# A change to a kernel

A Trainium2 kernel in raw Bass. Each change is traced through the code before it is run; then its result is given, and at the end why.

## The inputs

From the reference program:

~~~python
D_MODEL = 1024
BATCH = 1
SEQ = 2048
DEPTH = 1
HEAD_DIM = 64
ATTN_WIDTH = D_MODEL // 2
N_HEADS = ATTN_WIDTH // HEAD_DIM
N_KV_HEADS = 2
KV_GROUP = N_HEADS // N_KV_HEADS
KV_WIDTH = N_KV_HEADS * HEAD_DIM
WINDOW = 128
ATTN_BLOCK = 128
ROPE_THETA = 10000.0
NEG_INF = -1e30
LRU_WIDTH = D_MODEL - ATTN_WIDTH
LRU_BLOCKS = 8
LRU_BLOCK_DIM = LRU_WIDTH // LRU_BLOCKS
CONV_WIDTH = 4
LRU_C = 8.0
MIX_WIDTH = ATTN_WIDTH + LRU_WIDTH
IN_WIDTH = ATTN_WIDTH + 2 * KV_WIDTH + 2 * LRU_WIDTH
N_EXPERTS = 64
TOP_K = 8
N_GROUPS = 8
TOPK_GROUPS = 4
D_EXPERT = D_MODEL // 4
ROUTED_SCALE = 2.5
MOE_BLOCK = 128
ALPHA = (2.0 * DEPTH) ** 0.25
BETA = (8.0 * DEPTH) ** -0.25
NORM_EPS = 1e-5
kernel_name = "hymba_swa_rglru_moe_deepnorm"
_drawn_inputs = setup_inputs
def setup_inputs(seed: int = 0) -> dict:
    key = jax.random.key(seed)
    ks = jax.random.split(key, 32)
    L = DEPTH
    f32 = jnp.float32
    def nrm(k, shape, scale):
        return jax.random.normal(k, shape, f32) * scale
    u = jax.random.uniform(ks[8], (L, LRU_WIDTH), f32, minval=0.9, maxval=0.999)
    s = u ** (1.0 / LRU_C)
    lam = jnp.log(s) - jnp.log1p(-s)
    return {
        "x": nrm(ks[0], (BATCH, SEQ, D_MODEL), 1.0),
        "w_in": nrm(ks[1], (L, D_MODEL, IN_WIDTH), D_MODEL ** -0.5),
        "conv_w": nrm(ks[2], (L, CONV_WIDTH, LRU_WIDTH), CONV_WIDTH ** -0.5),
        "conv_b": nrm(ks[3], (L, LRU_WIDTH), 0.02),
        "w_rg": nrm(ks[4], (L, LRU_BLOCKS, LRU_BLOCK_DIM, LRU_BLOCK_DIM), LRU_BLOCK_DIM ** -0.5),
        "b_rg": nrm(ks[5], (L, LRU_WIDTH), 0.02),
        "w_ig": nrm(ks[6], (L, LRU_BLOCKS, LRU_BLOCK_DIM, LRU_BLOCK_DIM), LRU_BLOCK_DIM ** -0.5),
        "b_ig": nrm(ks[7], (L, LRU_WIDTH), 0.02),
        "lam": lam,
        "sinks": nrm(ks[9], (L, N_HEADS), 0.5),
        "g_attn": 1.0 + nrm(ks[10], (L, ATTN_WIDTH), 0.02),
        "g_lru": 1.0 + nrm(ks[11], (L, LRU_WIDTH), 0.02),
        "w_out": nrm(ks[12], (L, MIX_WIDTH, D_MODEL), MIX_WIDTH ** -0.5 * BETA),
        "ln1_g": 1.0 + nrm(ks[13], (L, D_MODEL), 0.02),
        "ln1_b": nrm(ks[14], (L, D_MODEL), 0.02),
        "w_router": nrm(ks[15], (L, D_MODEL, N_EXPERTS), D_MODEL ** -0.5),
        "e_bias": nrm(ks[16], (L, N_EXPERTS), 0.01),
        "w_gate": nrm(ks[17], (L, N_EXPERTS, D_MODEL, D_EXPERT), D_MODEL ** -0.5),
        "w_up": nrm(ks[18], (L, N_EXPERTS, D_MODEL, D_EXPERT), D_MODEL ** -0.5),
        "w_down": nrm(ks[19], (L, N_EXPERTS, D_EXPERT, D_MODEL), D_EXPERT ** -0.5 * BETA),
        "ws_gate": nrm(ks[20], (L, D_MODEL, D_EXPERT), D_MODEL ** -0.5),
        "ws_up": nrm(ks[21], (L, D_MODEL, D_EXPERT), D_MODEL ** -0.5),
        "ws_down": nrm(ks[22], (L, D_EXPERT, D_MODEL), D_EXPERT ** -0.5 * BETA),
        "ln2_g": 1.0 + nrm(ks[23], (L, D_MODEL), 0.02),
        "ln2_b": nrm(ks[24], (L, D_MODEL), 0.02),
    }
def setup_inputs(seed=0):
    import zlib
    import numpy as np
    out = dict(_drawn_inputs(seed))
    spreads = {}
    factors = {'b_rg': 4.924, 'b_ig': 4.215, 'sinks': 4.88, 'ln2_g': 2.912, 'ln2_b': 2.849}
    for name, (base, spread) in spreads.items():
        noise = np.random.default_rng([zlib.crc32(name.encode()), seed]).standard_normal(out[name].shape)
        drawn = base * np.exp(spread * noise) if base else spread * noise
        out[name] = __import__('jax').numpy.asarray(drawn.astype(out[name].dtype))
    for name, factor in factors.items():
        out[name] = (out[name] * factor).astype(out[name].dtype)
    return out
~~~

## The kernel

This version passes the check below. Parts that the changes do not touch are left out, as marked.

~~~python
from contextlib import ExitStack
import numpy as np
import concourse.bass as bass
from concourse import mybir
P = 128
D = 1024
SEQ = 2048
TILES = SEQ // P
KC = D // P
HD = 64
HEADS = 8
KVH = 2
ATT = 512
LRU = 512
LC = LRU // P
TAPS = 4
IN_W = 1792
Q_COL, KV_COL, XR_COL, YG_COL = 0, 512, 768, 1280
GROUP = 4
GT = GROUP * P
GROUPS = TILES // GROUP
EXPERTS = 64
TOP_K = 8
EGROUPS = 8
EG_SIZE = EXPERTS // EGROUPS
TOPK_GROUPS = 4
FE = 256
ROUTED_SCALE = 2.5
BLOCKS = SEQ * TOP_K // P + EXPERTS
ROW_W = D + EXPERTS
ROWS = SEQ + P
ALPHA = 2.0 ** 0.25
EPS = 1e-5
NEG = -1e30
LRU_C = 8.0
W_SLOTS = 2
# ... lines 37 to 42 stand in the diff
WORDS = BLOCKS + AHEAD
NEXT_BIT, RANK_BIT, FIRST_BIT = 6, 12, 19
F = mybir.dt.float32
FR = mybir.dt.float32r
I32 = mybir.dt.int32
U32 = mybir.dt.uint32
ALU = mybir.AluOpType
ACT = mybir.ActivationFunctionType
AX = mybir.AxisListType
def carry_wait(eng, passed):
    eng.sem_inc(passed, 1)
class Bank:
    def __init__(self, ctx, nc, name, shape, sem):
        self.tile = ctx.enter_context(nc.psum_tensor(name, shape, F))
        self.full = sem(name + "_full")
        self.done = sem(name + "_done")
# ... lines 59 to 70 left out
def bcast(ap, axis, n):
    pairs = [list(x) for x in ap.ap]
    pairs.insert(axis, [0, n])
    return bass.AP(tensor=ap.tensor, offset=ap.offset, ap=pairs)
def wo_view(raw_gu):
    return raw_gu[:].rearrange("p s k n -> p (s k n)").rearrange("p (k n) -> p k n", n=D)
def mixed_view(raw_d, n):
    return raw_d[:, 0, n, :].rearrange("p (k n) -> p k n", k=KC)
def mixer(nc, x, w_in, conv_w, conv_b, w_rg, b_rg, w_ig, b_ig, lam, sinks, g_attn, g_lru,
          ident, ident_h, cos_h, sin_h, mask_h, maskf_h, split_d, mixed, ssa, ssl,
          w_out, raw_gu, raw_d, wo_hi, wo_lo, shared, early):
    wo_in, wohi_s, wolo_s, mixed_in = early
    spent = []
    with ExitStack() as ctx:
        def sb(name, shape, dt=F):
            return ctx.enter_context(nc.sbuf_tensor(name, shape, dt))
        def sem(name):
            spent.append(nc.alloc_semaphore(name=name))
# ... lines 89 to 101 left out
        rows = sb("rows", [(TAPS + 5) * LC, P])
# ... lines 103 to 106 left out
        sp = sb("sp", [P, 8, LC])
# ... lines 108 to 117 left out
        V = sb("V", [P, GROUP + 1, P])
# ... lines 119 to 122 left out
        mx, nm, ds, es, den, dtot, rden = (small[:, i, :] for i in range(7))
# ... lines 124 to 138 left out
        T = {name: Use(psT[k % 2]) for k, name in enumerate(names)}
# ... lines 140 to 166 left out
        def raw_pieces(b):
            c = b % LC
            if b < LC:
                return [(slice(4 * h, 4 * h + 4), raw_xr[h](slice(0, 4), c)) for h in range(2)]
            if c < 2:
                return [(slice(0, KC), raw_yg01[:, :, c * P:(c + 1) * P])]
            return [(slice(4 * h, 4 * h + 4), raw_yg23[h][:, :, (c - 2) * P:(c - 1) * P]) for h in range(2)]
# ... lines 174 to 224 left out
        def _(sp_):
# ... lines 226 to 242 left out
            def load_wo(q):
                dst = wo_view(raw_gu)[:, 2 * q:2 * q + 2, :]
                if q >= 2:
                    sp_.dma_start(dst, w_out[0, 2 * q * P:(2 * q + 2) * P, :].rearrange("(k p) n -> p k n", p=P)).then_inc(wo_in[q], 16)
                    return
                for j in range(KVH):
                    rows = w_out[0, j * ATT // KVH:(j + 1) * ATT // KVH, :].rearrange("(c d) n -> d c n", d=HD)
                    sp_.dma_start(dst[j * HD:(j + 1) * HD], rows[:, 2 * q:2 * q + 2, :]).then_inc(wo_in[q], 16)
# ... lines 251 to 258 left out
            for h, t_ in enumerate((RG, IG)):
# ... lines 260 to 314 left out
            for n in range(2):
                sp_.dma_start(mixed_view(raw_d, n), mixed[n]).then_inc(mixed_in[n], 16)
# ... lines 317 to 360 left out
        def _(act):
            with nc.allow_non_contiguous_dma("small constants"):
                act.dma_start(lamc, lam[0].rearrange("(c p) -> p c", p=P)).then_inc(ident_lam_in, 16)
                act.dma_start(rows[0:TAPS * LC, :], conv_w[0].rearrange("k (c p) -> (k c) p", p=P)).then_inc(rows_in, 16)
                for i, v in ((0, conv_b), (1, b_rg), (2, b_ig), (4, g_lru)):
                    at = (TAPS + i) * LC
                    act.dma_start(rows[at:at + LC, :], v[0].rearrange("(c p) -> c p", p=P)).then_inc(rows_in, 16)
                at = (TAPS + 3) * LC
                for j in range(KVH):
                    act.dma_start(rows[at:at + LC, j * HD:(j + 1) * HD],
# ... lines 371 to 408 left out
            def sigmoid(name, dst, bias, c, g):
# ... lines 410 to 415 left out
                nc.scalar.activation(dst[:, c, :], u.tile[:], ACT.Sigmoid, bias=bias[:, c:c + 1]).then_inc(u.bank.done, 1)
# ... lines 417 to 451 left out
            def exps(i):
                act.wait_ge(ds_s, i + 1)
                nc.scalar.activation(es, ds, ACT.Exp)
# ... lines 455 to 550 left out
            for c in range(KC):
                act.wait_ge(wo_in[c // 2], 32 if c < 4 else 16)
                nc.scalar.activation(wo_hi[:, c, :], wo_view(raw_gu)[:, c, :], ACT.Copy).then_inc(wohi_s, 1)
            square_o(TILES - 1)
        @block.vector
        def _(dve):
            def low_x(t, g):
                u = T["x", t, g]
                dve.wait_ge(xhi_s, GROUP * g + t + 1)
                at = slice(t * P, (t + 1) * P)
                nc.vector.tensor_tensor(xT[1][:, :, at], u.tile[:], xT[0][:, :, at], ALU.subtract).then_inc(u.bank.done, 1)
# ... lines 562 to 566 left out
            def low_qkv():
                for n in range(4):
                    raw, cols = (raw_q, slice(0, KV_COL)) if n < 2 else (raw_kv, slice(KV_COL, XR_COL))
                    ks = slice(4 * (n % 2), 4 * (n % 2) + 4)
# ... lines 571 to 623 left out
            def gate(c, g):
# ... lines 625 to 630 left out
            def rope_part(part, i):
# ... lines 632 to 642 left out
                last = nc.vector.tensor_tensor(r1[:, :, 1, :], v[:, :, 0, :], s1, ALU.mult)
                if part:
                    if i % GROUP == GROUP - 1:
                        nc.vector.tensor_copy(V[:, 0, :], u.tile[:, P:2 * P])
                    last = nc.vector.tensor_copy(V[:, i % GROUP + 1, :], u.tile[:, P:2 * P])
                last.then_inc(u.bank.done, 1)
# ... lines 649 to 665 left out
            def scores_max(i):
# ... lines 667 to 674 left out
                nc.vector.tensor_tensor(ds, nm, nsink[:], ALU.subtract).then_inc(ds_s, 1)
# ... lines 676 to 706 left out
            for g in range(GROUPS):
# ... lines 708 to 776 left out
                if g < GROUPS - 1:
                    for c in range(LC):
                        gate(c, g)
            scan(GROUPS - 1, range(2, LC))
            divide(TILES - 1)
            for c in range(LC):
                gate(c, GROUPS - 1)
# ... lines 784 to 788 left out
            for c in range(WO_EARLY):
                dve.wait_ge(wohi_s, c + 1)
                nc.vector.tensor_tensor(wo_lo[:, c, :], wo_view(raw_gu)[:, c, :], wo_hi[:, c, :],
# ... lines 792 to 794 left out
        def _(pe):
# ... lines 796 to 822 left out
            def qkv(i):
                t = i % GROUP
                for name, col, n, pieces in (("q", Q_COL, ATT, 2), ("kv", KV_COL, 2 * P, 4)):
# ... lines 826 to 829 left out
                    for p, (w, x_, k) in enumerate(passes):
# ... lines 831 to 921 left out
            def turn_rows():
# ... lines 923 to 926 left out
                nc.tensor.transpose(u.tile[:, 0, 0:n], rows[:], ident[0:n, 0:n]).then_inc(u.bank.full, 1)
# ... lines 928 to 964 left out
class Step:
    def __init__(self, turn, k):
        self.n, self.turn, self.slot = turn * 2 + k, turn + k // 2, k % 2
    def next(self):
        return Step(self.turn, 1) if self.slot == 0 else Step(self.turn, 2)
    def wait(self, eng, sem, behind=0, per=1, of=None):
        eng.wait_ge(sem, (self.n + 1 - behind) * per + ((of - per) if of else 0))
# ... lines 972 to 974 left out
    def wait_slot(self, eng, sems, behind=0, per=1):
        eng.wait_ge(sems[self.slot], (self.turn + 1 - behind) * per)
def nothing(s):
    pass
def two_deep(eng, steps, head, tail):
# ... lines 980 to 992 left out
    last = steps // 2 - 1
    both(Step(last, 1), Step(last, 0))
    for f in tails:
        f(Step(last, 1))
def loads_ahead(eng, steps, load, store, last_store=None):
    load(Step(0, 0))
    with eng.Fori(0, steps // 2 - 2) as i:
        for k in range(2):
            load(Step(i, k + 1))
            store(Step(i, k))
    turn = steps // 2 - 2
    load(Step(turn, 1))
    for n in range(4):
        (store if n < 2 or last_store is None else last_store)(Step(turn, n))
def output_and_route(nc, passed, x, w_out, ln1_g, ln1_b, w_router, e_bias, ident, before_h, mixed, ssa, ssl,
                     htab, hT_d, mask, cum, raw_gu, raw_d, wo_hi, wo_lo, early, prefetch, row_out, hT_out, wt_out, acc, kept_out, spent, ahead, load_consts):
    wohi_s, wolo_s, mixed_in = early[1:]
    s_hi, s_lo, psG, psA, shared_in, hi_s, lo_s, first_in, gu_s = ahead
    HALF = KC // 2
    used_up = []
    routes = [(t, 2) for t in range(0, TILES, 2)]
    with ExitStack() as ctx:
        def sb(name, shape, dt=F):
            return ctx.enter_context(nc.sbuf_tensor(name, shape, dt))
        def ps(name, shape):
            return ctx.enter_context(nc.psum_tensor(name, shape, F))
        def sem(name):
            used_up.append(nc.alloc_semaphore(name=name))
            return used_up[-1]
        wo = wo_view(raw_gu)
        wr = sb("wrouter", [P, KC, EXPERTS])
        before = sb("before", [P, EGROUPS, EGROUPS])
# ... lines 1025 to 1030 left out
        mT = [mixed_view(raw_d, i) for i in range(2)]
# ... lines 1032 to 1162 left out
        def _(act):
# ... lines 1164 to 1187 left out
            def split_high(c):
                if c == 0:
                    act.wait_ge(shared_in, 16 * 3)
                nc.scalar.activation(s_hi[:, 2 * c:2 * c + 2, :], raw_gu[:, 1, 2 * c:2 * c + 2, :], ACT.Copy).then_inc(hi_s, 1)
# ... lines 1192 to 1214 left out
        def _(dve):
# ... lines 1216 to 1257 left out
            def group_scores(r):
# ... lines 1259 to 1263 left out
                for i in range(w):
                    at = slice(i * EGROUPS, (i + 1) * EGROUPS)
                    last = nc.vector.tensor_tensor(sel[:, at, :, :], bcast(s[:, at, :], 2, 2), bcast(b, 2, 2), ALU.add)
                link(last)
                first = sel[:, 0:G, 0, :]
                partner = bass.AP(tensor=first.tensor, offset=first.offset + 1,
# ... lines 1270 to 1281 left out
            def allowed(r):
# ... lines 1283 to 1288 left out
                for i in range(w):
                    last = nc.vector.max(top[:, i, :], msel[:, i, :])
                link(last)
                for i in range(w):
                    last = nc.vector.match_replace(out=rep[:, i, :], in_to_replace=top[:, i, :], in_values=msel[:, i, :],
                                                   imm_value=4 * NEG)
                link(last)
# ... lines 1296 to 1308 left out
            def split_low(c):
                dve.wait_ge(hi_s, c + 1)
                nc.vector.tensor_tensor(s_lo[:, 2 * c:2 * c + 2, :], raw_gu[:, 1, 2 * c:2 * c + 2, :], s_hi[:, 2 * c:2 * c + 2, :],
# ... lines 1312 to 1352 left out
        def _(pe):
            passes = ((mT_hi, wo_hi), (mT_hi, wo_lo), (mT_lo, wo_hi))
            def half(n, acc, k0, hf):
                for part, (left, right) in enumerate(passes):
# ... lines 1357 to 1371 left out
            def first_tile():
                pe.wait_ge(mhi_s, 1)
                for part, (left, right) in enumerate(passes):
# ... lines 1375 to 1429 left out
def place_and_share(nc, ident, consts, place_in, mask, cum, dpf, dbf, table, n_turns, idx, xg, gi, gi_s, x_in,
                    shared_in, raw_gu, raw_d, htab, hT_d, acc, prefetch_first, prefetch_second, row_out, hT_out, wt_out, kept_out, acc_out, spent, ahead, first_weights):
    s_hi, s_lo, psG, psO, _, _, _, _, gu_s = ahead
    trif, iota, token, blockno = consts
    hT, hT_hi, hT_lo, away, split, guhi_s, gulo_s, loaded = first_weights
# ... lines 1435 to 1437 left out
    with ExitStack() as ctx:
        def sb(name, shape, dt=F):
            return ctx.enter_context(nc.sbuf_tensor(name, shape, dt))
        def ps(name, shape):
            return ctx.enter_context(nc.psum_tensor(name, shape, F))
        def sem(name):
            return ctx.enter_context(nc.semaphore(name))
# ... lines 1445 to 1472 left out
        be = sb("be", [P, 4, 2])
# ... lines 1474 to 1518 left out
        d_pieces = [(raw_d[:, 1, c, :], s_d[:, 0, c, :], s_d[:, 1, c, :]) for c in range(FE // P)]
        PIECES = len(d_pieces)
        block = ctx.enter_context(nc.Block())
        halves = (slice(0, KC // 2), slice(KC // 2, KC))
# ... lines 1523 to 1566 left out
        def _(pool):
# ... lines 1568 to 1577 left out
            for k in range(2):
                nc.gpsimd.tensor_copy(gi[k][:], idx[:, k:k + 1]).then_inc(gi_s, 1)
                pool.wait_ge(gi_s, k + 1)
                nc.gpsimd.indirect_dma_start(out=xg[k][:], out_offset=None, in_=htab,
                                             in_offset=bass.IndirectOffsetOnAxis(ap=gi[k][:, 0:1], axis=0)).then_inc(x_in[k], 16)
        @block.scalar
        def _(act):
# ... lines 1585 to 1600 left out
            def places(n):
                if compared(n):
                    act.wait_ge(away_s, n // 3 + 1)
                else:
# ... lines 1605 to 1609 left out
                    for k in range(TOP_K):
                        last = nc.scalar.activation(away[n % 2][:, k, :], iota[:, 0:P], ACT.Abs, scale=-1.0, bias=dpf[:, n, k:k + 1])
                    last.then_inc(abs_s, 1)
# ... lines 1613 to 1616 left out
                    nc.scalar.activation(OP[n % RING][:], away[n % 2][:], ACT.Relu, scale=token[:, n:n + 1]).then_inc(hotp_s, 1)
                else:
                    nc.scalar.activation(OP[n % RING][:], away[n % 2][:], ACT.Relu, scale=token[:, TILES + n:TILES + n + 1],
                                         bias=token[:, n:n + 1]).then_inc(hotp_s, 1)
            high(2)
            for k in range(2):
                act.wait_ge(wt_out[k], 16 * TILES // 4)
            silu(0)
            for raw, hi, lo in d_pieces:
                nc.scalar.activation(hi, raw, ACT.Copy).then_inc(shared_hi_s, 1)
            for n in range(EARLY):
                if n + 1 < EARLY:
                    silu(n + 1)
                high_HT(n)
                if n + 3 < EARLY:
                    high(n + 3)
# ... lines 1633 to 1640 stand in the diff
                for t in dispatched(n):
                    places(t)
                if n == EARLY - 3:
                    for t in dispatched(n + 1):
                        places(t)
        @block.vector
        def _(dve):
            done = [0]
            def link(ins):
                done[0] += 1
                ins.then_inc(seq, 1)
                dve.wait_ge(seq, done[0])
            def low(n):
                dve.wait_ge(hThi_s, n - DONE + 1)
                nc.vector.tensor_tensor(hT_lo[n % 2][:], hT[n % 2][:], hT_hi[n % 2][:], ALU.subtract).then_inc(hTlo_s, 1)
            def product(n):
# ... lines 1657 to 1683 left out
            def positions():
# ... lines 1685 to 1688 left out
                for n in range(TILES):
                    last = nc.vector.max(d8[:, n, :], dm[:, n, :])
                link(last)
# ... lines 1692 to 1729 left out
            def codes():
# ... lines 1731 to 1733 left out
                at = be[:, 0, :]
                for q, bit in ((1, RANK_BIT), (2, NEXT_BIT)):
                    link(nc.vector.scalar_tensor_tensor(out=be[:, 0, :], in0=be[:, q, :], scalar=float(1 << bit), in1=at,
                                                        op0=ALU.mult, op1=ALU.add))
                nc.vector.scalar_tensor_tensor(out=code[:], in0=be[:, 3, :], scalar=float(1 << FIRST_BIT), in1=at,
# ... lines 1739 to 1746 left out
            def split_low(pieces, first):
                for n, (raw, hi, lo) in enumerate(pieces):
# ... lines 1749 to 1770 left out
            for n in range(EARLY):
# ... lines 1772 to 1780 left out
                if n == EARLY - 2:
                    indices()
                    dve.wait_ge(guhi_s, 1)
                    nc.vector.tensor_tensor(split[:, 1, halves[0], :], raw_gu[:, 0, halves[0], :], split[:, 0, halves[0], :],
# ... lines 1785 to 1798 left out
        def _(pe):
            pe.wait_ge(cast_s, 3)
            nc.tensor.matmul(psC[:, 0:EXPERTS], ones[:], cumb[:, TILES, :], start=True, stop=True).then_inc(count_s, 1)
            def row_ranks():
                pe.wait_ge(tri_s, 1)
                for hf in range(2):
                    t8 = slice(hf * 8, hf * 8 + 8)
# ... lines 1806 to 1839 left out
            def down(n):
# ... lines 1841 to 1846 left out
                for hf in range(2):
                    for part, (left, right) in enumerate(((HT_hi, 0), (HT_hi, 1), (HT_lo, 0))):
# ... lines 1849 to 1856 left out
                for j in range(2):
                    nc.tensor.matmul(psC[0:1, j * P:(j + 1) * P], code[:, j:j + 1], ident[:], start=True, stop=True).then_inc(row_s, 1)
            row_ranks()
            turn_H(0)
            gate_up(2, (0, 1, 2))
            down(0)
            for n in range(1, EARLY):
                turn_H(n)
                if n + 2 < EARLY:
                    gate_up(n + 2, (0,))
                    down(n)
                    gate_up(n + 2, (1, 2))
                for t in dispatched(n):
                    dispatch(t)
                if n == EARLY - 2:
                    nc.tensor.matmul(psD[:, 0:BLOCKS], zr[:, 0:P], zr[:], start=False, stop=True, skip_group_check=True).then_inc(disp_s, 1)
# ... lines 1873 to 1881 stand in the diff
        def sb(name, shape, dt=F):
            return ctx.enter_context(nc.sbuf_tensor(name, shape, dt))
        def ps(name, shape):
            return ctx.enter_context(nc.psum_tensor(name, shape, F))
        def sem(name):
            return ctx.enter_context(nc.semaphore(name))
        HALF = KC // 2
        gu_hi, gu_lo = gu[:, :, 0], gu[:, :, 1]
        sb("gap5", [P, 112])
        d_hi = sb("d_hi", [P, 2, FE // P, D], FR)
        d_lo = sb("d_lo", [P, 2, FE // P, D], FR)
        xT_hi = [sb(f"xT_hi{i}", [P, KC, P], FR) for i in range(2)]
        xT_lo = [sb(f"xT_lo{i}", [P, KC, P], FR) for i in range(2)]
        sg = sb("sg5", [P, FE])
        H = [sb(f"H5_{i}", [P, FE]) for i in range(2)]
        HT_hi = sb("HT_hi", [P, FE // P, P], FR)
# ... lines 1898 to 1903 left out
        gate_in, up_in, down_in = loaded
# ... lines 1905 to 1920 left out
        def load(eng, ap, high):
            _, v = nc.values_load_multi_w_load_instructions(
                ap, engines=[eng.engine], min_val=0, max_val=high,
                skip_runtime_bounds_check_because="the tables hold block counts and expert numbers clamped on the chip")
# ... lines 1925 to 1927 left out
        class Entry:
            def __init__(self, word):
                self.word = word
            def expert(self):
# ... lines 1932 to 1936 left out
            def slot(self):
# ... lines 1938 to 1940 left out
        def entries(eng, first, n):
            ap = table[0:1, first:first + n] if isinstance(first, int) else table[0:1, bass.ds(first, n)]
            return [Entry(v) for v in load(eng, ap, (1 << FIRST_BIT + 1) - 1)]
        GU_SPLITS = 2
        def parts(raw, slot):
            def piece(t, at, k):
                return t[:, bass.ds(at, 1) if not isinstance(at, int) else slice(at, at + 1), k, :].rearrange("p a k n -> p (a k) n")
            for t, hi, lo, k in ((wgu, gu_hi, gu_lo, slice(0, HALF)), (wgu, gu_hi, gu_lo, slice(HALF, KC)),
                                 (wd, d_hi, d_lo, slice(0, FE // P))):
                yield piece(t, raw, k), piece(hi, slot, k), piece(lo, slot, k)
        def when_first(eng, entry, body):
            with eng.If(entry.first() > 0):
                body()
            with eng.Else():
                eng.sem_inc(passed, 1)
        def steps(i):
            for n in range(TURN):
                s = Step(i * (TURN // 2) + n // 2, n % 2)
                yield n, s, n % 2
        def turns(eng, body):
            nt = eng.value_load(n_turns[0:1, 0:1], min_val=0, max_val=BLOCKS // TURN)
            with eng.Fori(0, BLOCKS // TURN // BUNCH) as j:
                with eng.If(j * BUNCH < nt):
                    with eng.Fori(0, BUNCH) as q:
                        i = j * BUNCH + q
                        with eng.If(i < nt):
                            body(i)
                        with eng.Else():
                            eng.sem_inc(passed, 1)
                with eng.Else():
                    eng.sem_inc(passed, 1)
            return nt
        @block.sync
        def _(sp):
            with sp.Fori(0, EXPERTS // W_SLOTS - 1) as i:
# ... lines 1976 to 1981 stand in the diff
                            sp.wait_ge(dlo_s, before)
# ... lines 1983 to 1991 stand in the diff
                carry_wait(sp, passed)
# ... lines 1993 to 2000 stand in the diff
                nc.gpsimd.tensor_copy(gi[slot][:], idx[:, bass.ds(b, 1)] if not isinstance(b, int) else idx[:, b:b + 1]).then_inc(gi_s, 1)
                pool.wait_ge(gi_s, nth)
                carry_wait(pool, passed)
                nc.gpsimd.indirect_dma_start(out=xg[slot][:], out_offset=None, in_=htab,
                                             in_offset=bass.IndirectOffsetOnAxis(ap=gi[slot][:, 0:1], axis=0)).then_inc(x_in[slot], 16)
            for b in range(2, AHEAD):
                pool.wait_ge(turned[1], b - 1)
                pool.wait_ge(pairw_s, b - 1)
                gather(b, b % 2, b + 1)
            for k in range(2):
                pool.wait_ge(acc_out[k], 16 * EARLY // 2)
            def body(i):
                for n, s, k in steps(i):
                    pool.wait_ge(turned[1], s.n + 3)
                    pool.wait_ge(pairw_s, s.n + 3)
                    carry_wait(pool, passed)
                    gather(s.n + AHEAD, k, s.n + AHEAD + 1)
                    nc.gpsimd.tensor_copy(si[k][:], idx[:, bass.ds(s.n, 1)]).then_inc(si_s, 1)
# ... lines 2019 to 2021 left out
                    pool.wait_ge(added[1 - k], (s.turn + k) * 16)
                    carry_wait(pool, passed)
                    nc.gpsimd.indirect_dma_start(out=acc, out_offset=bass.IndirectOffsetOnAxis(ap=si[k][:, 0:1], axis=0),
                                                 in_=y[k][:], in_offset=None, compute_op=ALU.add).then_inc(added[k], 16)
            nt = turns(pool, body)
            for k in range(2):
                pool.wait_ge(x_in[k], nt * (16 * TURN // 2) + 16 * AHEAD // 2)
            carry_wait(pool, passed)
        @block.scalar
        def _(act):
            def evac_x(nth, slot):
                for h in range(2):
                    act.wait_ge(turned[h], nth)
                    nc.scalar.activation(xT_hi[slot][:, h * HALF:(h + 1) * HALF, :], psX[h][:], ACT.Copy).then_inc(xhi_s[h], 1)
            def high(src, dst, done):
# ... lines 2037 to 2056 stand in the diff
                    high(src, hi, dhi_s)
            def silu(nth, slot, products):
                act.wait_ge(gu_s, nth)
                if products is not None:
                    act.wait_ge(H_s, products)
                nc.scalar.activation(sg[:], psG[slot][:, 0:FE], ACT.Silu).then_inc(silu_s, 1)
            high(*pieces[2][0:2], dhi_s)
            when_first(act, block0, lambda: split_gate_up(block0, None))
            silu(1, 0, None)
            evac_x(2, 1)
            when_first(act, block0, lambda: split_down(block0, None))
            when_first(act, block1, lambda: split_gate_up(block1, 1))
            def body(i):
                nexts = entries(act, i * TURN + 1, TURN + 1)
                for n, s, k in steps(i):
                    s.wait(act, HTps_s)
# ... lines 2073 to 2082 left out
        def _(dve):
            def evac_x(h, nth, slot):
                dve.wait_ge(xhi_s[h], nth)
                at = slice(h * HALF, (h + 1) * HALF)
                nc.vector.tensor_tensor(xT_lo[slot][:, at, :], psX[h][:], xT_hi[slot][:, at, :], ALU.subtract).then_inc(xlo_s[h], 1)
            def low(n, src, hi, dst):
                nc.vector.tensor_tensor(dst, src, hi, ALU.subtract).then_inc(dlo_s if n == 2 else gulo_s, 1)
            block0, block1 = entries(dve, 0, 2)
            pieces = list(parts(0, 1))
            def split_first(n):
                dve.wait_ge(*((dhi_s, 1) if n == 2 else (guhi_s, n + 1)))
                carry_wait(dve, passed)
                low(n, *pieces[n])
            def split(entry, n):
                raw = within(entry.next() & 1, 0, 1)
                src, hi, lo = list(parts(raw, 1 - entry.slot()))[n]
# ... lines 2099 to 2102 left out
                carry_wait(dve, passed)
                low(n, src, hi, lo)
            def pair_weight(entry, slot, gathered):
                dve.wait_ge(x_in[slot], gathered * 16)
                carry_wait(dve, passed)
                nc.vector.tensor_copy(pairw[slot][:], xg[slot][:, bass.ds(entry.expert() + D, 1)]).then_inc(pairw_s, 1)
            def product(nth, slot):
# ... lines 2110 to 2113 left out
                nc.vector.scalar_tensor_tensor(out=H[slot][:], in0=psG[slot][:, FE:2 * FE], scalar=pairw[slot][:],
# ... lines 2115 to 2148 left out
        def _(pe):
            def turn_x(slot, half):
                for c in range(HALF):
                    m = nc.tensor.transpose(psX[half][:, c, :], xg[slot][:, (half * HALF + c) * P:(half * HALF + c + 1) * P], ident[:])
                m.then_inc(turned[half], 1)
            def gate_up_high(nth, slot, entry):
# ... lines 2155 to 2159 left out
                w = entry.slot()
                carry_wait(pe, passed)
                for n, right in enumerate((gu_hi, gu_lo)):
                    for c in range(KC):
                        nc.tensor.matmul(psG[slot][:], xT_hi[slot][:, c, :],
                                         right[:, bass.ds(w, 1), c, :].rearrange("p a n -> p (a n)"),
                                         start=(n == 0 and c == 0), stop=False)
            def gate_up_low(nth, slot, entry):
                for h in range(2):
                    pe.wait_ge(xlo_s[h], nth)
                w = entry.slot()
                carry_wait(pe, passed)
                for c in range(KC):
                    m = nc.tensor.matmul(psG[slot][:], xT_lo[slot][:, c, :],
                                         gu_hi[:, bass.ds(w, 1), c, :].rearrange("p a n -> p (a n)"),
                                         start=False, stop=(c == KC - 1))
                m.then_inc(gu_s, 1)
            def turn_H(slot):
                for c in range(2):
                    m = nc.tensor.transpose(psH[:, c * P:(c + 1) * P], H[slot][:, c * P:(c + 1) * P], ident[:])
# ... lines 2180 to 2196 left out
            def body(i):
                words = entries(pe, i * TURN, TURN + 2)
                for n, s, k in steps(i):
                    w, r = words[n].slot(), words[n].rank()
# ... lines 2201 to 2204 left out
                    carry_wait(pe, passed)
                    s.wait(pe, HThi_s)
                    carry_wait(pe, passed)
                    for h in range(2):
                        for part, (left, right) in enumerate(((HT_hi, d_hi), (HT_hi, d_lo), (HT_lo, d_hi))):
                            if h == 0 and part == 2:
                                s.wait(pe, HTlo_s)
                                carry_wait(pe, passed)
                            for c in range(2):
                                m = nc.tensor.matmul(psY[:, h, :], left[:, c, :],
                                                     right[:, bass.ds(w, 1), c, h * 512:(h + 1) * 512].rearrange("p a n -> p (a n)"),
# ... lines 2216 to 2220 left out
                    carry_wait(pe, passed)
                    turn_H(1 - k)
                    pe.wait_ge(x_in[1 - k], (s.turn + k + 2) * 16 )
                    carry_wait(pe, passed)
# ... lines 2225 to 2229 left out
def late_view(raw_gu, raw_d, i):
    if i < 4:
        return raw_gu[:, 1, 2 * i:2 * i + 2, :].rearrange("p a b -> p (a b)").rearrange("p (k n) -> p k n", k=KC)
    return raw_d[:, 1, i - 4, :].rearrange("p (k n) -> p k n", k=KC)
def share_and_norm(nc, passed, ident, ln2_g, ln2_b, hT_d, acc, out, raw_gu, raw_d, shared_in, hT_in, n_turns, added):
    LATE = TILES - EARLY
    with ExitStack() as ctx:
        def sb(name, shape, dt=F):
            return ctx.enter_context(nc.sbuf_tensor(name, shape, dt))
        def ps(name, shape):
            return ctx.enter_context(nc.psum_tensor(name, shape, F))
        def sem(name):
            return ctx.enter_context(nc.semaphore(name))
        s_gu = sb("s_gu6", [P, 2, KC, 2 * FE], FR)
        s_d = sb("s_d6", [P, 2, FE // P, D], FR)
        hT = [late_view(raw_gu, raw_d, i) for i in range(HT_AHEAD)]
# ... lines 2246 to 2298 left out
        gu_pieces = [(raw_gu[:, 0, 2 * c:2 * c + 2, :], s_gu[:, 0, 2 * c:2 * c + 2, :], s_gu[:, 1, 2 * c:2 * c + 2, :]) for c in range(KC // 2)]
        d_pieces = [(raw_d[:, 0, c, :], s_d[:, 0, c, :], s_d[:, 1, c, :]) for c in range(FE // P)]
# ... lines 2301 to 2316 left out
        def _(sp):
# ... lines 2318 to 2329 left out
            for k in range(2):
                sp.wait_ge(added[k], nt * (16 * TURN // 2))
                carry_wait(sp, passed)
# ... lines 2333 to 2344 left out
        def _(pool):
# ... lines 2346 to 2355 left out
            def at(t):
                return slice(t, t + 1)
            def factors(t):
                link(nc.gpsimd.tensor_tensor(rstd[:, at(t)], ve[:, at(t)], nhalf[:], ALU.pow))
                nc.gpsimd.tensor_tensor(nmr[:, at(t)], nmean[:, at(t)], rstd[:, at(t)], ALU.mult).then_inc(factor_s, 1)
            def own_factors(t):
                pool.wait_ge(stat_s, 3 * own.index(t) + 3)
                nc.gpsimd.tensor_scalar(nmean[:, at(t)], mv[:, t, 0:1], -1.0, None, ALU.mult)
                link(nc.gpsimd.tensor_scalar(ve[:, at(t)], mv[:, t, 1:2], EPS, None, ALU.add))
                factors(t)
            def mean(t):
                pool.wait_ge(total_s, other.index(t) + 1)
                nc.gpsimd.tensor_scalar(nmean[:, at(t)], total[:, at(t)], -1.0 / D, None, ALU.mult).then_inc(nmean_s, 1)
            def other_factors(t):
                pool.wait_ge(square_s, other.index(t) + 1)
                pool.wait_ge(nmean_s, other.index(t) + 1)
                link(nc.gpsimd.tensor_scalar(ve[:, at(t)], square[:, at(t)], 1.0 / D, EPS, ALU.mult, ALU.add))
                factors(t)
            def last_factor(t):
                pool.wait_ge(stat_s, 3 * own.index(t) + 3)
                link(nc.gpsimd.tensor_scalar(ve[:, at(t)], mv[:, t, 1:2], EPS, None, ALU.add))
                nc.gpsimd.tensor_tensor(rstd[:, at(t)], ve[:, at(t)], nhalf[:], ALU.pow).then_inc(last_s, 1)
# ... lines 2378 to 2453 left out
        def _(dve):
            def split_low(pieces, first):
                for n, (raw, hi, lo) in enumerate(pieces):
# ... lines 2457 to 2534 left out
        def _(pe):
# ... lines 2536 to 2563 left out
            def down(n):
# ... lines 2565 to 2570 left out
                for hf in range(2):
                    for part, (left, right) in enumerate(((HT_hi, 0), (HT_hi, 1), (HT_lo, 0))):
# ... lines 2573 to 2581 left out
            for n in range(EARLY, TILES):
# ... lines 2583 to 2585 left out
                down(n)
                if n + 2 < TILES:
                    gate_up(n + 2, (1, 2))
def decoder_layer(nc, x, w_in, conv_w, conv_b, w_rg, b_rg, w_ig, b_ig, lam, sinks, g_attn, g_lru, w_out,
                  ln1_g, ln1_b, w_router, e_bias, w_gate, w_up, w_down, ws_gate, ws_up, ws_down, ln2_g, ln2_b,
# ... lines 2591 to 2596 left out
    with ExitStack() as ctx:
        def sb(name, shape, dt=F):
            return ctx.enter_context(nc.sbuf_tensor(name, shape, dt))
# ... lines 2600 to 2605 left out
        passed = ctx.enter_context(nc.semaphore("passed"))
        with ExitStack() as under:
            def sbu(name, shape, dt, side):
                return under.enter_context(nc.sbuf_tensor(name, shape, dt, side=side))
            wqkv_hi = sbu("wqkv_hi", [P, KC, XR_COL], FR, "left")
            IG = sbu("IG", [P, LC, GT], F, "left")
            wring = [sbu(f"wring{i}", [P, 2, KC, P], FR, "left") for i in range(2)]
            sbu("gap_right", [P, 96], F, "right")
            A = sbu("A", [P, LC, GT], F, "right")
            wqkv_lo = sbu("wqkv_lo", [P, KC, XR_COL], FR, "right")
            xT = [sbu(f"xT_{n}", [P, KC, GT], FR, "right") for n in ("hi", "lo")]
        shared = ([wqkv_hi, wqkv_lo], wring, xT, IG, A)
        with ExitStack() as under:
            raw_gu_lo = sbu("raw_gu_lo", [P, W_SLOTS, KC, 2 * FE], FR, "left")
        raw_gu = sb("raw_gu", [P, W_SLOTS, KC, 2 * FE])
        raw_d = sb("raw_d", [P, W_SLOTS, FE // P, D])
        early = ([ctx.enter_context(nc.semaphore(f"wo_in{i}")) for i in range(KC // 2)],
                 ctx.enter_context(nc.semaphore("wohi_s")), ctx.enter_context(nc.semaphore("wolo_s")),
                 [ctx.enter_context(nc.semaphore(f"mixed_in{i}")) for i in range(2)])
        out_weights = ExitStack()
        out_weights.enter_context(nc.sbuf_tensor("gap_wo", [P, 96], F, side="right"))
        wo_hi, wo_lo = (out_weights.enter_context(nc.sbuf_tensor(n, [P, KC, D], FR, side="right")) for n in ("wo_hi", "wo_lo"))
        spent = mixer(nc, x, w_in, conv_w, conv_b, w_rg, b_rg, w_ig, b_ig, lam, sinks, g_attn, g_lru,
              ident, ident_h, cos_h, sin_h, mask_h, maskf_h, split_d, mixed, ssa, ssl,
              w_out, raw_gu, raw_d, wo_hi, wo_lo, shared, early)
        loaded = [ctx.enter_context(nc.semaphore(n)) for n in ("gate_in", "up_in", "down_in")]
        shared_in = ctx.enter_context(nc.semaphore("shared_in"))
        hT_in = [ctx.enter_context(nc.semaphore(f"hT6_in{i}")) for i in range(HT_AHEAD)]
        kept_out = [ctx.enter_context(nc.semaphore(f"kept_out{i}")) for i in range(2)]
        added = [ctx.enter_context(nc.semaphore(f"added{i}")) for i in range(2)]
        row_out = [ctx.enter_context(nc.semaphore(f"row_out{i}")) for i in range(2)]
        hT_out = [ctx.enter_context(nc.semaphore(f"hT_out{i}")) for i in range(2)]
        wt_out = [ctx.enter_context(nc.semaphore(f"wt_out{i}")) for i in range(2)]
        shared_hi_s = ctx.enter_context(nc.semaphore("ahead_hi_s"))
        shared_lo_s = ctx.enter_context(nc.semaphore("ahead_lo_s"))
        first_in = [ctx.enter_context(nc.semaphore(f"first_in{i}")) for i in range(2)]
        shared_gu_s = ctx.enter_context(nc.semaphore("shared_gu_s"))
        def prefetch_shared(eng):
            load_expert(eng, *(w.unsqueeze(1) for w in (ws_gate, ws_up, ws_down)), 0, 1, raw_gu, raw_d, [shared_in] * 3)
        def prefetch_shared_again(eng):
            load_expert(eng, *(w.unsqueeze(1) for w in (ws_gate, ws_up, ws_down)), 0, 0, raw_gu, raw_d, [shared_in] * 3)
        def prefetch_hT(eng):
# ... lines 2648 to 2658 stand in the diff
            def sbr(name, shape):
                return routing.enter_context(nc.sbuf_tensor(name, shape, F))
            s_hi = routing.enter_context(nc.sbuf_tensor("s_hi", [P, KC, 2 * FE], FR))
            mask = sbr("mask", [P, TILES, EXPERTS])
            cum = sbr("cum", [P, TILES + 1, EXPERTS])
            dpf = sbr("dpf", [P, TILES, TOP_K])
            dbf = sbr("dbf", [P, TILES, TOP_K])
            consts = (sbr("trif", [P, P]), sbr("iota", [P, BLOCKS]), sbr("token", [P, 2 * TILES]), sbr("blockno", [P, 2]))
            psG0 = routing.enter_context(nc.psum_tensor("psG0", [P, 2 * FE], F))
            psO = routing.enter_context(nc.psum_tensor("psO", [P, 2, 512], F))
            ahead = (s_hi, raw_gu_lo[:, 1], [psG0[:], psO[:, 0, :]], psO, shared_in, shared_hi_s, shared_lo_s, first_in, shared_gu_s)
            def load_consts(eng):
                trif, iota, token, blockno = consts
                eng.dma_start(trif[:], tri_h[:, 0, :]).then_inc(place_in, 16)
                eng.dma_start(iota[:], bcast(iota_h, 0, P)).then_inc(place_in, 16)
                with nc.allow_non_contiguous_dma("small constants"):
                    eng.dma_start(token[:], token_h).then_inc(place_in, 16)
                    eng.dma_start(blockno[:], blockno_h).then_inc(place_in, 16)
            spent = output_and_route(nc, passed, x, w_out, ln1_g, ln1_b, w_router, e_bias, ident, before_h, mixed,
                             ssa[:], ssl[:], htab, hT_d, mask, cum, raw_gu, raw_d, wo_hi, wo_lo, early, prefetch_shared,
                             row_out, hT_out, wt_out, acc, kept_out, spent, ahead, load_consts)
# ... lines 2680 to 2682 left out
            gathered.enter_context(nc.sbuf_tensor("gap_gu", [P, 80], F, side="right"))
            gi_s = gathered.enter_context(nc.semaphore("gi_s"))
            x_in = [gathered.enter_context(nc.semaphore(f"xg_in{i}")) for i in range(2)]
# ... lines 2686 to 2693 left out
            first_split.enter_context(nc.sbuf_tensor("held_half", [P, 2, KC, 2 * FE], FR, side="right"))
            guhi_s = gathered.enter_context(nc.semaphore("guhi_s"))
            gulo_s = gathered.enter_context(nc.semaphore("gulo_s"))
            acc_out = [gathered.enter_context(nc.semaphore(f"acc_out{i}")) for i in range(2)]
            place_and_share(nc, ident, consts, place_in, mask, cum, dpf, dbf, table, n_turns, idx, xg, gi, gi_s, x_in,
                            shared_in, raw_gu, raw_d, htab, hT_d, acc, prefetch_first, prefetch_second, row_out, hT_out, wt_out, kept_out, acc_out, spent, ahead,
                            (hT4, hT4_hi, hT4_lo, away4, gu[:, 1], guhi_s, gulo_s, loaded))
        first_split.close()
        gathered.enter_context(nc.sbuf_tensor("held_whole", [P, 2, 2, KC, 2 * FE], FR, side="right"))
        y = [sb(f"y5_{i}", [P, D]) for i in range(2)]
        si = [sb(f"si{i}", [P, 1], I32) for i in range(2)]
        experts(nc, passed, w_gate, w_up, w_down, ident, htab, acc, table, n_turns, idx, xg, gi, gi_s, x_in, acc_out, gu, guhi_s, gulo_s, raw_gu, raw_d,
                loaded, y, si, added,
                prefetch_shared_again, prefetch_hT)
        gathered.close()
        share_and_norm(nc, passed, ident, ln2_g, ln2_b, hT_d, acc, out, raw_gu, raw_d, shared_in, hT_in, n_turns, added)
# ... lines 2710 to 2729 left out
_INS = ["x", "w_in", "conv_w", "conv_b", "w_rg", "b_rg", "w_ig", "b_ig", "lam", "sinks", "g_attn", "g_lru", "w_out",
        "ln1_g", "ln1_b", "w_router", "e_bias", "w_gate", "w_up", "w_down", "ws_gate", "ws_up", "ws_down",
        "ln2_g", "ln2_b"]
_OUTS = [((1, SEQ, D), "float32")]
def kernel(**inputs):
# ... lines 2735 to 2741 left out
    for name in _INS + list(consts):
        a = _np.ascontiguousarray(inputs[name] if name in inputs else consts[name])
        arrays[f"in_{name}_dram"] = a
        args.append(nc.dram_tensor(f"in_{name}_dram", a.shape, _mybir.dt.from_np(a.dtype), kind="ExternalInput").ap())
    for i, (shape, dtype) in enumerate(_OUTS):
        dt = _mybir.dt.from_np(_np.dtype(dtype))
        args.append(nc.dram_tensor(f"out_{i}_dram", shape, dt, kind="ExternalOutput").ap())
# ... lines 2749 to 2752 left out
~~~

## The check

Each version is built for the chip and then run in the instruction-level simulator with its race detector on. The run must end, and the outputs must be finite and agree with the reference within bounds. A version can fail by a data race, a semaphore race, a deadlock, NaN or inf, wrong values, a read of memory that it has not written, or a refusal by the build. The simulator fills memory that was never written with NaN and refuses most reads of bytes that still belong to an earlier tile. The race detector takes semaphore waits and drains, with what follows from them, as order. Queue order serves between TensorE's matmuls and transposes, except in the row-tile case below; on another engine it does not order a compute instruction's write after an earlier compute instruction's read, whatever the distance. It also counts as data races, when nothing orders them, two engines on one PSUM bank and 32-partition quadrant, reads included; two matmuls from different row tiles of one tiling mode into one bank and quadrant; and two Pool instructions in which different Q7 cores both read or both write the same 16 partitions, the cores being counted from each operand's start partition. A wait on an engine's compute instruction covers its earlier compute instructions. Most reads of SBUF or PSUM bytes last written under another tensor's name are refused, padding included.

## Change 1, to the kernel above

~~~diff
--- before.py
+++ after.py
@@ -37,6 +37,7 @@
 AHEAD = 4
 EARLY = 8
 HT_AHEAD = 6
+GU_PARTS, D_PARTS = 4, 2
 TURN = 2
 BUNCH = 8
 WO_EARLY = 2
@@ -1633,8 +1634,8 @@
                 if n == EARLY - 2:
                     act.wait_ge(gu_s, EARLY)
                     act.wait_ge(disp_s, TILES)
-                    act.wait_ge(loaded[0], 16)
-                    act.wait_ge(loaded[1], 16)
+                    act.wait_ge(loaded[0], 16 * GU_PARTS)
+                    act.wait_ge(loaded[1], 16 * GU_PARTS)
                     for at in halves:
                         nc.scalar.activation(split[:, 0, at, :], raw_gu[:, 0, at, :], ACT.Copy).then_inc(guhi_s, 1)
                     continue
@@ -1873,9 +1874,21 @@
                     table_row()
                 if n + 2 >= EARLY:
                     down(n)
-def load_expert(eng, w_gate, w_up, w_down, expert, slot, wgu, wd, loaded):
-    for w, sm, dst in zip((w_gate, w_up, w_down), loaded, (wgu[:, slot, :, 0:FE], wgu[:, slot, :, FE:], wd[:, slot])):
-        eng.dma_start(dst, w[0, expert].rearrange("(k p) n -> p k n", p=P)).then_inc(sm, 16)
+def weight_parts(w, dst, down, by_run=False):
+    n = D_PARTS if down else GU_PARTS
+    each = (FE // P if down else KC) // n
+    rows = w.rearrange("a (p k) n -> p (a k) n" if by_run and not down else "a (k p) n -> p (a k) n", p=P)
+    for q in range(n):
+        at = slice(q * each, (q + 1) * each)
+        yield dst[:, at, :], rows[:, at, :]
+def load_expert(eng, w_gate, w_up, w_down, expert, slot, wgu, wd, loaded, in_parts=False):
+    gate, up = wgu[:, slot, :, 0:FE], wgu[:, slot, :, FE:]
+    for w, sm, dst in zip((w_gate, w_up, w_down), loaded, (gate, up, wd[:, slot])):
+        if in_parts:
+            for to, rows in weight_parts(w[0, expert:expert + 1], dst, w is w_down, by_run=False):
+                eng.dma_start(to, rows).then_inc(sm, 16)
+        else:
+            eng.dma_start(dst, w[0, expert].rearrange("(k p) n -> p k n", p=P)).then_inc(sm, 16)
 def experts(nc, passed, w_gate, w_up, w_down, ident, htab, acc, table, n_turns, idx, xg, gi, gi_s, x_in, acc_out, gu, guhi_s, gulo_s, wgu, wd, loaded, y, si, added,
             prefetch_shared, prefetch_hT):
     with ExitStack() as ctx:
@@ -1976,6 +1989,7 @@
                 for s in range(W_SLOTS):
                     e = i * W_SLOTS + W_SLOTS + s
                     before = sp.value_load(table[0:1, bass.ds(e + WORDS, 1)], min_val=0, max_val=EXPERTS)
+                    ahead = (down_in, D_PARTS, e, 0)
                     for w, sm, dst in ((w_gate, gate_in, wgu[:, s, :, 0:FE]), (w_up, up_in, wgu[:, s, :, FE:]),
                                        (w_down, down_in, wd[:, s])):
                         if sm is down_in:
@@ -1983,9 +1997,13 @@
                         else:
                             sp.wait_ge(gulo_s, 2 * before)
                         carry_wait(sp, passed)
-                        sp.wait_ge(sm, e * 16)
-                        carry_wait(sp, passed)
-                        sp.dma_start(dst, w[0, bass.ds(e, 1)].rearrange("a (k p) n -> p (a k) n", p=P)).then_inc(sm, 16)
+                        n = D_PARTS if sm is down_in else GU_PARTS
+                        for q, (to, rows) in enumerate(weight_parts(w[0, bass.ds(e, 1)], dst, sm is down_in, by_run=False)):
+                            last, of, loads, part = ahead
+                            sp.wait_ge(last, loads * (16 * of) + 16 * (part - 1))
+                            carry_wait(sp, passed)
+                            sp.dma_start(to, rows).then_inc(sm, 16)
+                            ahead = (sm, n, e, q + 1)
             for s, prefetch in enumerate((prefetch_shared, prefetch_hT)):
                 before = sp.value_load(table[0:1, WORDS + EXPERTS + s:WORDS + EXPERTS + s + 1], min_val=0, max_val=EXPERTS)
                 sp.wait_ge(dlo_s, before)
@@ -1993,8 +2011,8 @@
                 sp.wait_ge(gulo_s, 2 * before)
                 carry_wait(sp, passed)
                 prefetch(sp)
-            for sm in (gate_in, up_in, down_in):
-                sp.wait_ge(sm, 16 * EXPERTS)
+            for sm, parts_ in ((gate_in, GU_PARTS), (up_in, GU_PARTS), (down_in, D_PARTS)):
+                sp.wait_ge(sm, 16 * parts_ * EXPERTS)
         @block.gpsimd
         def _(pool):
             def gather(b, slot, nth):
@@ -2037,20 +2055,20 @@
                 carry_wait(act, passed)
                 nc.scalar.activation(dst, src, ACT.Copy).then_inc(done, 1)
             block0, block1 = entries(act, 0, 2)
-            act.wait_ge(down_in, 16)
+            act.wait_ge(down_in, 16 * D_PARTS)
             pieces = list(parts(0, 1))
             evac_x(1, 0)
             def split_gate_up(entry, before):
                 e = entry.next()
-                act.wait_ge(gate_in, e * 16 + 16)
-                act.wait_ge(up_in, e * 16 + 16)
+                act.wait_ge(gate_in, (e + 1) * (16 * GU_PARTS))
+                act.wait_ge(up_in, (e + 1) * (16 * GU_PARTS))
                 if before is not None:
                     act.wait_ge(gu_s, before)
                 for src, hi, lo in list(parts(within(e & 1, 0, 1), 1 - entry.slot()))[0:2]:
                     high(src, hi, guhi_s)
             def split_down(entry, before):
                 e = entry.next()
-                act.wait_ge(down_in, e * 16 + 16)
+                act.wait_ge(down_in, (e + 1) * (16 * D_PARTS))
                 if before is not None:
                     act.wait_ge(yps_s[1], before)
                 for src, hi, lo in list(parts(within(e & 1, 0, 1), 1 - entry.slot()))[2:]:
@@ -2648,11 +2666,11 @@
             for i in range(HT_AHEAD):
                 eng.dma_start(late_view(raw_gu, raw_d, i), hT_d[EARLY + i]).then_inc(hT_in[i], 16)
         def prefetch_first(eng):
-            load_expert(eng, w_gate, w_up, w_down, 0, 0, raw_gu, raw_d, loaded)
+            load_expert(eng, w_gate, w_up, w_down, 0, 0, raw_gu, raw_d, loaded, in_parts=True)
         def prefetch_second(eng):
-            for sm in loaded:
-                eng.wait_ge(sm, 16)
-            load_expert(eng, w_gate, w_up, w_down, 1, 1, raw_gu, raw_d, loaded)
+            for sm, n in zip(loaded, (GU_PARTS, GU_PARTS, D_PARTS)):
+                eng.wait_ge(sm, 16 * n)
+            load_expert(eng, w_gate, w_up, w_down, 1, 1, raw_gu, raw_d, loaded, in_parts=True)
         place_in = ctx.enter_context(nc.semaphore("place_in"))
         gathered = ExitStack()
         with ExitStack() as routing:
~~~

### Trace

1. The diff, in order.
- Constants `GU_PARTS, D_PARTS = 4, 2`.
- Scalar waits on `loaded[0]`, `loaded[1]` go from 16 to 64.
- New `weight_parts`; `load_expert` gains `in_parts`. They touch `raw_gu`, `raw_d` and `loaded`, three semaphores.
- Sync loop: each weight is loaded in 4, 4 and 2 pieces, with a chained wait held in the tuple `ahead`. It touches `gate_in`, `up_in`, `down_in`, `wgu`, `wd`.
- End waits of the sync queue become 4096, 4096 and 2048.
- Scalar waits: 32 on `down_in` at first, then `(e + 1) * 64` for gate and up, `(e + 1) * 32` for down.
- `prefetch_first` and `prefetch_second` load in parts; the second waits for 64, 64 and 32.

2. Shapes in `weight_parts`. For gate, `w[0, expert:expert + 1]` is [1, 1024, 256]. With `by_run=False` the view is `"a (k p) n -> p (a k) n"`, giving [128, 8, 256]. `each = 8 // 4 = 2`, so q = 0..3 gives chunks 0:2, 2:4, 4:6, 6:8. The destination `wgu[:, slot, :, 0:FE]` is [128, 8, 256], cut to [128, 2, 256]. For down, [1, 256, 1024] becomes [128, 2, 1024] with `each = 1`. All eight or two chunks are written once, at the places the old single DMA used. The `w is w_down` test tells down from the others, since the zip passes the same objects. In the loop `sm is down_in` does it, and `w[0, bass.ds(e, 1)]` keeps the leading axis. Shapes and coverage agree.

3. Do the shared-expert loads still count right? `prefetch_shared` uses the default `in_parts=False`, so three DMAs reach `shared_in`, and `act.wait_ge(shared_in, 16 * 3)` stands unchanged. Totals agree.

4. First expert. `prefetch_first` issues gate q0..q3, up q0..q3, down q0, q1 without waits between them. Totals are 64, 64, 32. Its consumers wait for the full totals: `loaded[0], 16 * GU_PARTS` and `down_in, 16 * D_PARTS`. `prefetch_second` issues nothing until `eng.wait_ge(sm, 16 * n)` has seen all of them, so no second-expert increment can help fill 64, 64 or 32. Several DMAs counted together on one semaphore are sound here because the wait asks for the sum.

5. Second expert. It adds gate 64 -> 128, up 64 -> 128, down 32 -> 64, again with no wait between its parts. The sync loop starts at i = 0, s = 0, so e = 2. The first wait on each piece comes from
`sp.wait_ge(last, loads * (16 * of) + 16 * (part - 1))`.
For gate q0, `ahead = (down_in, D_PARTS, e, 0)`: 2 * 32 - 16 = 48 on `down_in`. At that time expert 1's down q0 and down q1 may both be in flight, each worth 16 above 32. What makes 48 true? Either q0 completing, q1 completing, or a mix of engine completions from both. Was anything between them that orders them? In `load_expert` the two stand as adjacent `eng.dma_start(to, rows).then_inc(sm, 16)` calls with no wait.

6. Could other waits have settled both first? Before gate q0 of e = 2 stand `sp.wait_ge(gulo_s, 2 * before)` and this one. The table's `before` gives the count of splits needed; slot 0 holds expert 0, so it concerns expert 0's pieces, which are gate and up pieces of an earlier load. Its exact table value is computed in omitted lines. Nothing about `gulo_s` says expert 1's down pieces have landed.

7. The chain inside e = 2.
- gate q1: `ahead = (gate_in, 4, 2, 1)`, wait 128. Gate q0 of expert 2 is already issued and raises the same semaphore. Expert 1's four gate pieces were not individually awaited, so 128 can be met by three of them plus q0.
- gate q2: part 2, wait 144. Gate q0 and q1 are both out; either can supply the 16.
- gate q3: wait 160, with q1 and q2 possibly out.
- up q0: wait `gate_in` 176, leaving gate q3 possibly out.
- up q1, q2, q3: 128, 144, 160 on `up_in`. down q0: 176 on `up_in`. down q1: `down_in` 64, with q0 of e = 2 already raising it.
Each wait deliberately leaves the newest DMA pending, and within one weight that DMA shares the semaphore waited on.

8. Does queue order rescue this? All are issued from SP. The Trainium skill's page on DMA says completion is not FIFO per issuing engine. It also says that with two DMAs in flight on one semaphore, a wait for the first one's count can pass on the second one's early engine completions. With 128 partitions each piece uses 16 DMA engines, all finishing independently. So the claim "the older one is done" does not follow from the count.

9. Effect on the consumer. Expert 1's gate is read after `act.wait_ge(gate_in, (e + 1) * (16 * GU_PARTS))`, 128 for e = 1. Formerly `sp.wait_ge(sm, e * 16)` kept expert 2's gate DMA from being issued before 16 * 2 was reached, so its increment could not fill the count. Now gate q0 of expert 2 is issued after only `down_in >= 48`. With gate q3 of expert 1 pending, 48 + 16 on top of 64 still reads 128. The ScalarE copy of `wgu` slot 1 may then read a piece not landed. This is also a possible data race, but it enters through the ambiguous wait.

10. Middle trip, e = 33 (i = 15, s = 1): gate q0 waits `down_in` 1040. Expert 32's down q1 was issued after `down_in >= 1024`, with q0 out, so q0 and q1 can both be pending. The same ambiguity appears with steady-state loads. Last trip, e = 63: gate q2 waits 4048 with q0 and q1 out. Same again.

11. Is there a deadlock? Expert 63's last pieces bring 4096, 4096, 2048, and the end waits ask exactly for those. Every chained threshold is at most what has already been issued: 48 of 64, 128 of 192, 144 of 192 + 64. No wait asks for a DMA not yet issued. The registers hold non-negative values, as e is at least 2. No hang follows.

12. Remaining places. The shared prefetches after the loop wait on `dlo_s` and `gulo_s`, and use `shared_in` and `hT_in`, separate semaphores. No new SBUF tensor is made, so space is unchanged.

13. Weighing. The first ambiguity met is `down_in >= 48` at e = 2, followed by `gate_in >= 128` and 144 in that trip. The multiple possible increments do not depend on the routing data. The possible stale weight read comes second, since it enters through the ambiguous wait. Coverage, totals and shapes hold. The residual doubt is whether the checker treats SP-issued DMAs on one queue as completing in order; the earlier `sp.wait_ge(sm, e * 16)` suggests one in-flight load per semaphore was needed. The forecast is a semaphore race.

Verdict before the run: it fails with a semaphore race (chance of passing: 20 in 100).

### Result

The version failed with a semaphore race.

~~~text
SemaphoreRace: SP (I-8262) waits for semaphore $174 down_in >= 48, which can be met by SP (I-7202) (incremented it to 48) and also by SP (I-7203) (incremented it to 64): on hardware the wait may pass after either.
~~~

## Trying a fix

Step 5 found this fault: I-8262 is the wait of gate q0 at e = 2, and I-7202 and I-7203 are likely expert 1's down q0 and q1. Step 7's waits share it. Each part needs its own semaphore's earlier parts complete before issue.

~~~diff
--- before.py
+++ after.py
@@ -1990,5 +1990,4 @@
                     e = i * W_SLOTS + W_SLOTS + s
                     before = sp.value_load(table[0:1, bass.ds(e + WORDS, 1)], min_val=0, max_val=EXPERTS)
-                    ahead = (down_in, D_PARTS, e, 0)
                     for w, sm, dst in ((w_gate, gate_in, wgu[:, s, :, 0:FE]), (w_up, up_in, wgu[:, s, :, FE:]),
                                        (w_down, down_in, wd[:, s])):
@@ -2000,9 +1999,7 @@
                         n = D_PARTS if sm is down_in else GU_PARTS
                         for q, (to, rows) in enumerate(weight_parts(w[0, bass.ds(e, 1)], dst, sm is down_in, by_run=False)):
-                            last, of, loads, part = ahead
-                            sp.wait_ge(last, loads * (16 * of) + 16 * (part - 1))
+                            sp.wait_ge(sm, e * (16 * n) + 16 * q)
                             carry_wait(sp, passed)
                             sp.dma_start(to, rows).then_inc(sm, 16)
-                            ahead = (sm, n, e, q + 1)
             for s, prefetch in enumerate((prefetch_shared, prefetch_hT)):
                 before = sp.value_load(table[0:1, WORDS + EXPERTS + s:WORDS + EXPERTS + s + 1], min_val=0, max_val=EXPERTS)
~~~

Each wait now asks for every increment issued so far on its own semaphore: 128, 144, 160, 176 for gate at e = 2 and 64, 80 for down. Later increments follow the wait, so the totals that ScalarE awaits are also exact. Parts of different weights may still overlap. No wait exceeds what was issued, so no deadlock is expected. The remaining risk is a fault in left-out lines that the race hid. Chance of passing: 85 in 100.

The patched version passed the check.

The run confirms that the waits on each weight's own semaphore close the reported race and shows no second fault; the patched version was not run on a chip. It cures the fault but orders more than is needed, so the statement above that each part needs its own semaphore's earlier parts complete before issue is too strict. One wait per weight, for `e * (16 * n)` before its first part, would also count every increment issued so far on that semaphore, and the parts could then be issued without waits between them, as in `prefetch_second`; that form was not run. The patch gives up the overlap inside one weight, and the throttle from one weight to the next: parts of three weights may now be in flight at once.

## Why change 1 failed

An increment that a wait does not count is safe if it is ordered after the wait or after the increments counted; the two down pieces had neither order. Before the change, `sp.wait_ge(sm, e * 16)` stood before each load of the loop and asked for all issued so far on that semaphore. On a chip step 9's stale weight read was possible.

The trace in hindsight. Step 5 decided it. Step 11 is false in its totals, "128 of 192" and "144 of 192 + 64": when gate q1 of e = 2 waits for 128, 144 is issued, and when gate q2 waits for 144, 160 is issued. Its no-hang conclusion still stands. Step 6 rested on left-out table lines. The result settles the doubt of step 13: the checker does not order these two SP DMAs by their queue. The stale weight read of step 9 is not in the message; in the patched version gate q0 of expert 2 waits for 128 on `gate_in`, so that it cannot fill expert 1's count.

To carry over. When one DMA is split into pieces on a shared semaphore, compare each wait, on whichever engine, with the total that may have been issued when it passes. A threshold below that total is ambiguous unless the increments that it does not count are ordered after those that it counts, for example by a wait for the full count before the later pieces are issued.
